# A change to a kernel

A Trainium2 kernel in raw Bass. Each change is traced through the code before it is run; then its result is given, and at the end why.

## The inputs

From the reference program:

~~~python
D_MODEL = 1024
BATCH = 1
SEQ = 256
DEPTH = 2
DEC_BATCH = 8
DEC_SEQ = 4
PAST_LEN = 2048
PAGE_SIZE = 128
N_A_LAYERS = DEPTH // 2
N_B_LAYERS = DEPTH - N_A_LAYERS
N_DENSE = (DEPTH + 1) // 2
N_MOE = DEPTH // 2
CONV_CH = D_MODEL
CONV_W = 31
HEAD_DIM = 64
N_HEADS = D_MODEL // HEAD_DIM
N_KV_HEADS = 4
GROUP = N_HEADS // N_KV_HEADS
WINDOW = 128
BLOCK = WINDOW
NUM_BUCKETS = 32
MAX_DISTANCE = 128
D_FF = 2816
N_EXPERTS = 8
TOP_K = 2
D_FF_EXPERT = 3584
EPS = 1e-6
kernel_name = 'yoco_conformer_swa_sink_moe_step'
_drawn_inputs = setup_inputs
def setup_inputs(seed: int = 0) -> dict:
    key = jax.random.key(seed)
    ks = iter(jax.random.split(key, 40))
    def nrm(shape, scale):
        return jax.random.normal(next(ks), shape, jnp.float32) * scale
    def gain(shape):
        return 1.0 + nrm(shape, 0.02)
    HD = N_HEADS * HEAD_DIM
    return {
        'x_prompt': nrm((BATCH, SEQ, D_MODEL), 1.0),
        'x_sample': nrm((DEC_BATCH, DEC_SEQ, D_MODEL), 1.0),
        'state_conv': nrm((N_A_LAYERS, DEC_BATCH, CONV_W - 1, CONV_CH), 0.5),
        'cache_k_win': nrm((DEC_BATCH, WINDOW, N_KV_HEADS, HEAD_DIM), 1.0),
        'cache_v_win': nrm((DEC_BATCH, WINDOW, N_KV_HEADS, HEAD_DIM), 1.0),
        'g_conv_norm': gain((N_A_LAYERS, D_MODEL)),
        'w_pw1': nrm((N_A_LAYERS, D_MODEL, 2 * CONV_CH), D_MODEL ** -0.5),
        'b_pw1': nrm((N_A_LAYERS, 2 * CONV_CH), 0.02),
        'w_dw': nrm((N_A_LAYERS, CONV_W, CONV_CH), CONV_W ** -0.5),
        'b_dw': nrm((N_A_LAYERS, CONV_CH), 0.02),
        'g_ln': gain((N_A_LAYERS, CONV_CH)),
        'b_ln': nrm((N_A_LAYERS, CONV_CH), 0.02),
        'w_pw2': nrm((N_A_LAYERS, CONV_CH, D_MODEL), CONV_CH ** -0.5),
        'b_pw2': nrm((N_A_LAYERS, D_MODEL), 0.02),
        'g_kv_norm': gain((D_MODEL,)),
        'w_kv': nrm((D_MODEL, 2 * N_KV_HEADS * HEAD_DIM), D_MODEL ** -0.5),
        'g_k_norm': gain((HEAD_DIM,)),
        'g_attn_norm': gain((N_B_LAYERS, D_MODEL)),
        'w_q': nrm((N_B_LAYERS, D_MODEL, HD), D_MODEL ** -0.5),
        'g_q_norm': gain((N_B_LAYERS, HEAD_DIM)),
        'sinks': nrm((N_B_LAYERS, N_HEADS), 1.0),
        'w_o': nrm((N_B_LAYERS, HD, D_MODEL), HD ** -0.5),
        'rel_bias': nrm((NUM_BUCKETS, N_HEADS), 0.5),
        'g_ffn_norm': gain((N_DENSE, D_MODEL)),
        'w_gate': nrm((N_DENSE, D_MODEL, D_FF), D_MODEL ** -0.5),
        'w_up': nrm((N_DENSE, D_MODEL, D_FF), D_MODEL ** -0.5),
        'w_down': nrm((N_DENSE, D_FF, D_MODEL), D_FF ** -0.5),
        'g_moe_norm': gain((N_MOE, D_MODEL)),
        'w_router': nrm((N_MOE, D_MODEL, N_EXPERTS), D_MODEL ** -0.5),
        'w_e_gate': nrm((N_MOE, N_EXPERTS, D_MODEL, D_FF_EXPERT), D_MODEL ** -0.5),
        'w_e_up': nrm((N_MOE, N_EXPERTS, D_MODEL, D_FF_EXPERT), D_MODEL ** -0.5),
        'w_e_down': nrm((N_MOE, N_EXPERTS, D_FF_EXPERT, D_MODEL), D_FF_EXPERT ** -0.5),
    }
def setup_inputs(seed=0):
    import zlib
    import numpy as np
    out = dict(_drawn_inputs(seed))
    spreads = {}
    factors = {'g_kv_norm': 8.09,
     'g_attn_norm': 27.073,
     'g_q_norm': 35.761,
     'sinks': 18.446,
     'g_ffn_norm': 3.633,
     'b_ln': 2.754,
     'g_moe_norm': 8.0}
    for name, (base, spread) in spreads.items():
        noise = np.random.default_rng([zlib.crc32(name.encode()), seed]).standard_normal(out[name].shape)
        drawn = base * np.exp(spread * noise) if base else spread * noise
        out[name] = __import__('jax').numpy.asarray(drawn.astype(out[name].dtype))
    for name, factor in factors.items():
        out[name] = (out[name] * factor).astype(out[name].dtype)
    return out
~~~

## The kernel

This version passes the check below. Parts that the changes do not touch are left out, as marked.

~~~python
from contextlib import ExitStack
import numpy as np
import concourse.bass as bass
from concourse import mybir
F32 = mybir.dt.float32
F32R = mybir.dt.float32r
I32 = mybir.dt.int32
ALU = mybir.AluOpType
ACT = mybir.ActivationFunctionType
AX = mybir.AxisListType
P = 128
D = 1024
KT_D = D // P
SEQ, NB, DS = 256, 8, 4
NS = NB * DS
T = SEQ + NS
TT = [(0, 128), (128, 128), (256, NS)]
CW = 31
HD, NH, NKV, GR = 64, 16, 4, 4
WIN = 128
FF, FE, NE, TOP_K = 2816, 3584, 8, 2
FT = FF // P
FH = FT // 2
EPS = 1e-6
MASKED = -1e30
UNIT = 2048
BPU = UNIT // P
CH = 256
NCH = FE // CH
UPE = 3 * NCH
LAND, RING = 6, 4
RAW = 4
SLOTS = 128
PASSES = -(-T // SLOTS)
GATES_AT = KT_D + 2
NOT_HERE = 4096.0
PE_CONV = 3
POOL_CONV = 1
DVE_CONV = KT_D - PE_CONV
TAPS_BETWEEN = 6
TAPS = 8
GROUPS = [range(a, min(a + TAPS, CW)) for a in range(0, CW, TAPS)]
DOWN_UNITS = -(-KT_D * FH // BPU)
U_PW1 = 0
U_PW2 = U_PW1 + KT_D
U_GU = [U_PW2 + KT_D // 2, 0]
U_DOWN = [U_GU[0] + FH, 0]
U_GU[1] = U_DOWN[0] + DOWN_UNITS
U_DOWN[1] = U_GU[1] + FH
U_K = U_DOWN[1] + DOWN_UNITS
U_V = U_K + 1
U_Q = U_V + 1
U_O = U_Q + KT_D // 2
DENSE = U_O + KT_D // 2
DOWN_LAST = KT_D * FH - BPU * (DOWN_UNITS - 1)
VEC = {}
# ... lines 57 to 62 left out
NVEC = _at
CON = {}
# ... lines 65 to 69 left out
NCON = _at
NREL = 33
RLEN = 384
def build(nc, io):
    with ExitStack() as ctx:
        def sb(name, shape, dt=F32, stack=ctx):
            return stack.enter_context(nc.sbuf_tensor(name, shape, dt))
        def sem(name):
            return ctx.enter_context(nc.semaphore(name))
        bank = [ctx.enter_context(nc.psum_tensor(f"bank{i}", [P, 512], F32)) for i in range(8)]
        STAT, MEAN = bank[7], bank[6]
# ... lines 81 to 83 left out
        X = sb("X", [P, KT_D, T])
# ... lines 85 to 93 left out
        def phase(*tensors):
            phases[0] += 1
            with ExitStack() as stack:
                return [sb(f"{n}_{phases[0]}", s, dt, stack) for n, s, dt in tensors]
# ... lines 98 to 113 left out
        bias, S, pT, SS, bias_o = phase(
            *attn, ("bias", [P, 2, GR, 2 * P], F32), ("S", [P, 2, GR * 2 * P], F32),
            ("pT", [P, 2, 512], F32), ("SS", [P, 4, WIN + NS], F32), ("bias_o", [P, 4, NB, DS], F32))[8:]
        raw_flat = raw[:].rearrange("p a t -> p (a t)")
        QZ = raw_flat[:, 0:16 * 64].rearrange("p (n b r) -> p n b r", n=2, b=NB)
        bias_c = raw_flat[:, 1024:1024 + WIN]
        bias_n = small[:, 0, 28:28 + DS]
        r_tok = small[:, 1, 28:31]
        pTc = sq[:].rearrange("p a t -> p (a t)")[:, 0:512]
        pTn = stats[:].rearrange("p a t -> p (a t)")[0:NS, 0:512]
        moe = [("d_hi0", [P, UNIT], F32R), ("d_hi1", [P, UNIT], F32R),
               ("d_lo0", [P, UNIT], F32R), ("d_lo1", [P, UNIT], F32R),
               ("oe_hi", [SLOTS, D], F32R), ("oe_lo", [SLOTS, D], F32R), ("pick", [P, 3, SLOTS], F32),
               ("PT", [SLOTS, T], F32R), ("tok", [P, 3, 2], F32), ("slot_row", [SLOTS, 1], I32),
               ("slot_gate", [SLOTS, 1], F32), ("slot_of", [P, 3, PASSES * NE + 1], F32),
               ("gate_of", [P, 3, PASSES * NE + 1], F32), ("lg", [P, 6, 3, NE], F32), ("rt", [P, 3], F32),
               ("cmp", [P, 2, 3, NE, NE], F32), ("top", [P, 16], F32), ("trips", [1, 2], I32)]
        (d_hi0, d_hi1, d_lo0, d_lo1, oe_hi, oe_lo, pick, PT, tok, slot_row, slot_gate, slot_of, gate_of, lg, rt,
         cmp_, top, trips, xe_hi, xe_lo, xt, silu_g, he, heT_hi, heT_lo) = phase(
            *moe, ("xe_hi", [P, D], F32R), ("xe_lo", [P, D], F32R), ("xt", [SLOTS, D], F32),
            ("silu_g", [P, CH], F32), ("he", [SLOTS, CH], F32), ("heT_hi", [P, CH], F32R), ("heT_lo", [P, CH], F32R))
        Hm, H_tok, zero_row = phase(*moe, ("Hm", [P, KT_D, T], F32), ("H_tok", [P, 3, D], F32),
                                    ("zero_row", [1, D], F32))[-3:]
        d_hi, d_lo = [d_hi0, d_hi1], [d_lo0, d_lo1]
        def v(name, k=0, n=1):
            a = VEC[name][0] + k
            return vec[:, a:a + n]
        def c(name):
            return con[:, CON[name][0]:CON[name][1]]
        ident = c("ident")
# ... lines 144 to 172 left out
        in_bias = [sem("in_bias0"), sem("in_bias1")]
        sc_done, s_ready, nm_ready, es_arg, p_ready, pn_ready = (
            sem(n) for n in ("sc_done", "s_ready", "nm_ready", "es_arg", "p_ready", "pn_ready"))
        pT_done, pT_ready, pv_done, o_hi_ready, o_ready = (
            sem(n) for n in ("pT_done", "pT_ready", "pv_done", "o_hi_ready", "o_ready"))
        kq_copied = sem("kq_copied")
        qz_zero, kq_scaled, rt_done, rt_ready = (sem(n) for n in ("qz_zero", "kq_scaled", "rt_done", "rt_ready"))
        qz_ready, kc_ready, in_bias_s = sem("qz_ready"), sem("kc_ready"), sem("in_bias_s")
        wo_done, x_attn = sem("wo_done"), sem("x_attn")
        hm_ready, lg_done, lg_ready, htok_done, htok_ready, ex_ready, sel_ready, pos_done, route_ready = (
            sem(n) for n in ("hm_ready", "lg_done", "lg_ready", "htok_done", "htok_ready", "ex_ready",
                             "sel_ready", "pos_done", "route_ready"))
        h_stored, rt_inverse, htok_scaled, rows_placed, rows_ready, gates_ready, xt_ready, oe_hi_ready, zero_made, pick_zero, zero_stored, rows_seen = (
            sem(n) for n in ("h_stored", "rt_inverse", "htok_scaled", "rows_placed", "rows_ready", "gates_ready",
                             "xt_ready", "oe_hi_ready", "zero_made", "pick_zero",
                             "zero_stored", "rows_seen"))
        P_ready, gathered, xe_hi_ready, xe_ready, PT_done, PT_ready = (
            sem(n) for n in ("P_ready", "gathered", "xe_hi_ready", "xe_ready", "PT_done", "PT_ready"))
        esilu_ready, he_ready, heT_done, heT_hi_ready, heT_ready = (
            sem(n) for n in ("esilu_ready", "he_ready", "heT_done", "heT_hi_ready", "heT_ready"))
        oe_ready, y_done, y_added = (
            sem(n) for n in ("oe_ready", "y_done", "y_added"))
        stored, conv_stored, kv_stored = sem("stored"), sem("conv_stored"), sem("kv_stored")
        STEPS = [(0, 0), (0, 1), (1, 0), (1, 1), None, (2, 0), (2, 1), (3, 0), (3, 1)]
        TURNS = [0]
        for _step in STEPS:
            TURNS.append(TURNS[-1] + (2 if _step is None else _step[1] + 1))
        owner = [i for i in range(len(STEPS)) for _ in range(TURNS[i + 1] - TURNS[i])]
        OUT_STEPS = [i for i, _step in enumerate(STEPS) if _step is None or _step[0] % 2 == 1]
        FIRST_UNITS = [(0, 0), (0, 1), (1, 0), (1, 1)]
        def sample_out(rows, ng, i):
            return bank[6][rows, 256 * ng:256 * ng + 256].rearrange("p (b i g t) -> p i g b t", b=NB, i=2, g=GR)[:, i]
        def sample_rows(dst, rows, ng):
            return dst[rows, GR * ng:GR * ng + GR, SEQ:T].rearrange("p g (b t) -> p g b t", b=NB)
        def h_number(a, k):
            return KT_D * a + k if a < 3 else 3 * KT_D + 2 * k + (a - 3)
        def toeplitz(head, n_heads, rows, first, cols):
            per_head = P * RLEN
            return bass.AP(tensor=io["rel_rows"].tensor, offset=head * per_head + first,
                           ap=[[RLEN - 1, rows], [per_head, n_heads], [1, cols]])
        h_rows = nc.dram_tensor("h_rows", [T + 1, D], F32, kind="Internal").ap()
        block = ctx.enter_context(nc.Block())
        @block.sync
        def _(sp):
# ... lines 217 to 246 left out
            for half in range(2):
                sp.wait_ge(y_added, n_trips * KT_D + 4 * (half + 1))
                sp.dma_start(io["y"][:, 4 * half:4 * half + 4, :], X[:, 4 * half:4 * half + 4, :]).then_inc(stored, 16)
            sp.wait_ge(stored, 32)
# ... lines 251 to 253 left out
        def _(pe):
            def mm3(out, w, x, start, stop):
                pe.matmul(out, w[0], x[0], start=start, stop=False)
                pe.matmul(out, w[0], x[1], start=False, stop=False)
                return pe.matmul(out, w[1], x[0], start=False, stop=stop)
            def wblock(n, i):
                a, b = i * P, (i + 1) * P
                return w_hi[n % RING][:, a:b], w_lo[n % RING][:, a:b]
            def H(k, a=0, b=T):
                return H_hi[:, k, a:b], H_lo[:, k, a:b]
            def G(k):
                return G_hi[:, k, :], G_lo[:, k, :]
            def wait_h(a, k):
                m = h_number(a, k)
                pe.wait_ge(h_ready[m % 2], m // 2 + 1)
            def mean_part(q, k):
                pe.wait_ge(sq_ready, KT_D * q + k + 1)
                pe.matmul(STAT[:, 0:T], c("mean_d"), sq[:, k % 2, :], start=(k == 0),
                          stop=(k == KT_D - 1)).then_inc(sq_summed, 1)
# ... lines 273 to 378 left out
            def head_mean(i):
                pe.wait_ge(kq_sq, i + 1)
                if i >= 2:
                    pe.wait_ge(kq_sd, i - 1)
                pe.matmul(bank[4 + i % 2][:, 0:T], c("mean_head"), sq[:, i % 2, :], start=True,
                          stop=True).then_inc(kq_ms, 1)
# ... lines 385 to 496 left out
            def route_sums(k):
                pe.wait_ge(sq_ready, KT_D * 4 + k + 1)
                pe.wait_ge(hm_ready, k + 1)
                if k == 0:
                    pe.wait_ge(pick_zero, 1)
                    pe.matmul(STAT[:, 0:32], ident, pick[:, 0, 0:32], start=True, stop=False)
                for i, (t0, nt) in enumerate(TT):
# ... lines 504 to 509 left out
                if k == KT_D - 1:
                    pe.matmul(STAT[:, 0:32], ident, pick[:, 0, 0:32], start=False, stop=True).then_inc(lg_done, 1)
            def to_tokens(k):
                if k >= 4:
                    pe.wait_ge(htok_ready, 3)
                for i, (t0, nt) in enumerate(TT):
                    last = pe.transpose(bank[4 + i][0:nt, P * (k % 4):P * (k % 4) + P], Hm[:, k, t0:t0 + nt], ident)
                if k % 4 == 3:
                    last.then_inc(htok_done, 1)
# ... lines 519 to 543 left out
                    m = TT[j][1]
                    pe.matmul(STAT[0:nt, 32 + NE * i:32 + NE * i + NE], (c("before") if j == i else c("ones"))[0:m, 0:nt],
                              sel[0:m, j, :], start=(j == 0), stop=(j == i))
            for j in range(3):
                m = TT[j][1]
                last = pe.matmul(STAT[:, 64:64 + NE], c("ones")[0:m, :], sel[0:m, j, :], start=(j == 0), stop=(j == 2))
            last.then_inc(pos_done, 1)
            def gather(trip, h):
                pe.wait_ge(xt_ready, 16 * (trip + 1))
                for k in range(4):
                    last = pe.transpose(bank[4 + h][:, P * k:P * k + P], xt[:, (4 * h + k) * P:(4 * h + k + 1) * P], ident)
                last.then_inc(gathered, 1)
            def slot_rows(out):
                for j, (t0, nt) in enumerate(TT):
                    last = pe.matmul(out[:, 0:2], pick[0:nt, j, :], tok[0:nt, j, :], start=(j == 0), stop=(j == 2))
                last.then_inc(rows_placed, 1)
            def turn_picks():
                for j, (t0, nt) in enumerate(TT):
                    last = pe.transpose(bank[7][:, t0:t0 + nt], pick[0:nt, j, :], ident[0:nt, 0:nt])
                last.then_inc(PT_done, 1)
            pe.wait_ge(P_ready, 1)
            slot_rows(bank[0])
            pe.wait_ge(htok_ready, 6)
            gather(0, 0)
            gather(0, 1)
            pe.wait_ge(route_ready, 1)
            n_trips = pe.value_load(trips[0:1, 1:2], min_val=NE, max_val=PASSES * NE)
            def back(trip, k, out=bank[7], banks=1):
                pe.wait_ge(oe_ready, trip * 2 + 2)
                pe.wait_ge(PT_ready, trip + 1)
                if k >= banks:
                    pe.wait_ge(y_added, trip * KT_D + (k - banks + 1))
                if banks == 1 and k == 0:
                    pe.wait_ge(gates_ready, trip + 1)
                pe.matmul(out[:, 0:T], oe_hi[:, P * k:P * k + P], PT[:, :], start=True, stop=False)
                pe.matmul(out[:, 0:T], oe_lo[:, P * k:P * k + P], PT[:, :], start=False, stop=True).then_inc(y_done, 1)
            with pe.Fori(0, n_trips) as trip:
                def gate_up(ch, h):
                    n = DENSE + 2 * ch + h
                    pe.wait_ge(split, trip * (2 * NCH) + n + 1)
                    for k in range(4):
                        kk = 4 * h + k
                        last = mm3(bank[ch % 2][:, :], (xe_hi[:, kk * P:kk * P + P], xe_lo[:, kk * P:kk * P + P]),
                                   (w_hi[n % RING][:, 512 * k:512 * k + 512], w_lo[n % RING][:, 512 * k:512 * k + 512]),
                                   kk == 0, kk == KT_D - 1)
                    last.then_inc(used, 1)
                def turn(ch):
                    pe.wait_ge(he_ready, trip * NCH + ch + 1)
                    for k in range(2):
                        last = pe.transpose(bank[6][:, P * k:P * k + P], he[:, P * k:P * k + P], ident)
                    last.then_inc(heT_done, 1)
                def down(ch):
                    pe.wait_ge(heT_ready, trip * NCH + ch + 1)
                    if ch == 0:
                        pe.wait_ge(oe_ready, trip * 2 + 2)
                    pe.wait_ge(d_split, trip * NCH + ch + 1 + 2)
                    for h in range(2):
                        for k in range(2):
                            a = D * k + 512 * h
                            last = mm3(bank[2 + h][:, :], (heT_hi[:, P * k:P * k + P], heT_lo[:, P * k:P * k + P]),
                                       (d_hi[ch % 2][:, a:a + 512], d_lo[ch % 2][:, a:a + 512]),
                                       ch == 0 and k == 0, ch == NCH - 1 and k == 1)
                    last.then_inc(d_used, 1)
                pe.wait_ge(xe_ready, trip * 2 + 1)
                gate_up(0, 0)
                pe.wait_ge(xe_ready, trip * 2 + 2)
                gate_up(0, 1)
                for ch in range(NCH):
                    if ch + 1 < NCH:
                        gate_up(ch + 1, 0)
                        turn(ch)
                        gate_up(ch + 1, 1)
                    else:
                        with pe.If(trip < n_trips - 1):
                            gather(trip + 1, 0)
                        turn(ch)
                        with pe.If(trip < n_trips - 1):
                            gather(trip + 1, 1)
                    down(ch)
                    if 1 <= ch <= KT_D:
                        back(trip, ch - 1)
                    if ch == GATES_AT:
                        pe.wait_ge(y_added, trip * KT_D + KT_D)
                        turn_picks()
                    if ch == GATES_AT + 1:
                        with pe.If(trip < n_trips - 1):
                            pe.wait_ge(P_ready, trip + 2)
                            pe.wait_ge(PT_ready, trip + 2)
                            slot_rows(bank[7])
            for k in range(KT_D):
                back(n_trips, k, bank[4 + k % 4], 4)
        @block.scalar
        def _(act):
            act.dma_start(con[:], io["con"]).then_inc(in_con, 16)
            act.dma_start(vec[:], io["vec"]).then_inc(in_vec, 16)
            n_hi = 0
            def hi_to(m):
                nonlocal n_hi
                while n_hi < min(m, DENSE):
                    n = n_hi
                    act.wait_ge(landed[n % LAND], 16 * (n // LAND + 1))
                    if n >= RING:
                        act.wait_ge(used, n - RING + 1)
                    cols = DOWN_LAST * P if n in (U_DOWN[0] + DOWN_UNITS - 1, U_DOWN[1] + DOWN_UNITS - 1) else UNIT
                    act.copy(w_hi[n % RING][:, 0:cols], land[n % LAND][:, 0:cols]).then_inc(hi_done, 1)
                    n_hi += 1
            def square(q, src, k):
                if KT_D * q + k >= 2:
                    act.wait_ge(sq_summed, KT_D * q + k - 1)
                act.activation(sq[:, k % 2, :], src[:, k, :], ACT.Square).then_inc(sq_ready, 1)
            def root(q):
                act.wait_ge(sq_summed, KT_D * (q + 1))
                act.activation(sd[:], STAT[:, 0:T], ACT.Sqrt, bias=c("eps")).then_inc(sd_ready, 1)
            def h_hi(a, k, dst):
                m = h_number(a, k)
                act.wait_ge(raw_ready, m + 1)
                act.copy(dst[:, k, :], raw[:, m % RAW, :]).then_inc(h_hi_ready, 1)
            for k in range(KT_D):
                act.wait_ge(in_x[k // 2], 16)
# ... lines 663 to 669 left out
            def tap(w):
                act.wait_ge(u_ready, 1)
                x, scale = Up[:, 0, w:w + SEQ], w_dw[:, 0, w:w + 1]
                if w == 0:
                    act.activation(C[:, 0, 0:SEQ], x, ACT.Identity, scale=scale, bias=v("b_dw", 0)).then_inc(tap_ready, 1)
                else:
                    if w > 4:
                        act.wait_ge(tap_added, w - 4)
                    act.activation(prod[:, w % 4, :], x, ACT.Identity, scale=scale).then_inc(tap_ready, 1)
# ... lines 679 to 718 left out
            for half in range(2):
                for i in range(FH):
# ... lines 721 to 725 left out
                    if half == 1:
                        act.wait_ge(down_done, KT_D)
                    act.copy(A_hi[:, f % (FH + 1), :], raw[:, f % RAW, :]).then_inc(a_hi_ready, 1)
                for d in range(KT_D):
                    hi_to(U_DOWN[half] + min(DOWN_UNITS, FH * d // BPU) + RING)
# ... lines 731 to 741 left out
            def head_copy(i):
                act.wait_ge(kq_done, i + 1)
                act.copy(K[:, i, :] if i < 2 else Q[:, i - 2, :], bank[i if i < 2 else (i - 2) % 4][:, 0:T]).then_inc(kq_copied, 1)
            def head_square(i):
                src = K[:, i, :] if i < 2 else Q[:, i - 2, :]
                act.wait_ge(kq_scaled, i + 1)
                if i >= 2:
                    act.wait_ge(kq_ms, i - 1)
                act.activation(sq[:, i % 2, :], src, ACT.Square).then_inc(kq_sq, 1)
            def head_root(i):
                act.wait_ge(kq_ms, i + 1)
                if i >= 2:
                    act.wait_ge(kq_ready, i - 1)
                act.activation(raw[:, 2 + i % 2, :], bank[4 + i % 2][:, 0:T], ACT.Sqrt, bias=c("eps")).then_inc(kq_sd, 1)
# ... lines 756 to 764 left out
            act.copy(r_tok[:, 0:2], bank[6][:, 0:2])
            act.copy(r_tok[0:NS, 2:3], bank[6][0:NS, 2:3]).then_inc(rt_ready, 1)
            act.wait_ge(rt_ready, 1)
            for i, (t0, nt) in enumerate(TT):
# ... lines 769 to 813 left out
            for s in range(len(STEPS)):
# ... lines 815 to 820 left out
                for m in range(TURNS[s], TURNS[s + 1]):
# ... lines 822 to 824 left out
                    if STEPS[s] is not None:
                        act.copy(pT[:, m % 2, :], bank[4 + m % 2][:, :]).then_inc(pT_ready, 1)
                    elif m == TURNS[s]:
                        act.copy(pTc, bank[4 + m % 2][:, :]).then_inc(pT_ready, 1)
                    else:
                        act.copy(pTn, bank[4 + m % 2][0:NS, :]).then_inc(pT_ready, 1)
                if s == 0:
                    act.wait_ge(kq_ready, 2 + KT_D)
# ... lines 833 to 839 left out
            def expert_hi(trip, ch, j):
                u = 3 * ch + j
                act.wait_ge(landed[(DENSE + u) % LAND], trip * (16 * UPE // LAND) + 16 * ((DENSE + u) // LAND + 1))
                if j < 2:
                    n = DENSE + 2 * ch + j
                    act.wait_ge(used, trip * (2 * NCH) + n - RING + 1)
                    act.copy(w_hi[n % RING][:], land[(DENSE + u) % LAND][:]).then_inc(hi_done, 1)
                else:
                    act.wait_ge(d_used, trip * NCH + ch + 1)
                    act.copy(d_hi[ch % 2][:], land[(DENSE + u) % LAND][:]).then_inc(d_hi_done, 1)
            def h_tok(h):
                if h == 0:
                    act.wait_ge(kv_stored, 80)
                act.wait_ge(htok_done, h + 1)
                if h == 1:
                    act.wait_ge(rt_inverse, 1)
                for i, (t0, nt) in enumerate(TT):
                    if h == 0:
                        act.copy(H_tok[0:nt, i, 0:512], bank[4 + i][0:nt, :]).then_inc(htok_ready, 1)
                    else:
                        act.activation(H_tok[0:nt, i, 512:1024], bank[4 + i][0:nt, :], ACT.Identity,
                                       scale=rt[0:nt, i:i + 1]).then_inc(htok_ready, 1)
            for k in range(KT_D):
                act.wait_ge(x_attn, k + 1)
# ... lines 864 to 868 left out
            act.wait_ge(lg_done, 1)
            act.activation(rt[:], STAT[:, 0:3], ACT.Sqrt, bias=c("eps")).then_inc(sd_ready, 1)
            act.wait_ge(lg_ready, 1)
            act.activation(lg[:, 2], lg[:, 3], ACT.Exp).then_inc(ex_ready, 1)
            h_tok(1)
            act.wait_ge(htok_scaled, 3)
            act.wait_ge(htok_ready, 6)
            for i, (t0, nt) in enumerate(TT):
                act.dma_start(h_rows[t0:t0 + nt, :], H_tok[0:nt, i, :]).then_inc(h_stored, 16)
            expert_hi(0, *FIRST_UNITS[3])
            expert_hi(0, 0, 2)
            expert_hi(0, 1, 2)
            act.wait_ge(route_ready, 1)
            n_trips = act.value_load(trips[0:1, 1:2], min_val=NE, max_val=PASSES * NE)
            def xe_split(first, h):
                act.wait_ge(gathered, first + h + 1)
                act.copy(xe_hi[:, 512 * h:512 * h + 512], bank[4 + h][:, :]).then_inc(xe_hi_ready, 1)
            xe_split(0, 0)
            xe_split(0, 1)
            with act.Fori(0, n_trips) as trip:
                for ch in range(NCH):
                    act.wait_ge(used, trip * (2 * NCH) + DENSE + 2 * ch + 2)
                    act.activation(silu_g[:], bank[ch % 2][:, 0:CH], ACT.Silu).then_inc(esilu_ready, 1)
                    if ch == GATES_AT + 1:
                        act.wait_ge(PT_done, trip + 1)
                        act.copy(PT[:, :], bank[7][:, 0:T]).then_inc(PT_ready, 1)
                    if 2 <= ch + 1 < NCH:
                        expert_hi(trip, ch + 1, 2)
                    elif ch + 1 == NCH:
                        with act.If(trip < n_trips - 1):
                            xe_split((trip + 1) * 2, 0)
                    act.wait_ge(heT_done, trip * NCH + ch + 1)
                    act.wait_ge(d_used, trip * NCH + ch + 2)
                    act.copy(heT_hi[:], bank[6][:, 0:CH]).then_inc(heT_hi_ready, 1)
                    if ch + 2 < NCH:
                        expert_hi(trip, ch + 2, 0)
                        expert_hi(trip, ch + 2, 1)
                    elif ch + 2 == NCH:
# ... lines 907 to 915 left out
                act.wait_ge(d_used, trip * NCH + NCH + 2)
                act.wait_ge(gates_ready, trip + 1)
                for h in range(2):
                    act.activation(oe_hi[:, 512 * h:512 * h + 512], bank[2 + h][:, :], ACT.Identity,
                                   scale=slot_gate[:, 0:1]).then_inc(oe_hi_ready, 1)
                with act.If(trip < n_trips - 1):
                    expert_hi(trip, NCH + 1, 2)
        @block.vector
        def _(dve):
            count = [0]
            def seq(ins):
                count[0] += 1
                ins.then_inc(dve_seq, 1)
                dve.wait_ge(dve_seq, count[0])
            n_lo = 0
            def lo_to(m):
                nonlocal n_lo
                while n_lo < min(m, DENSE):
                    n = n_lo
                    cols = DOWN_LAST * P if n in (U_DOWN[0] + DOWN_UNITS - 1, U_DOWN[1] + DOWN_UNITS - 1) else UNIT
                    dve.wait_ge(hi_done, n + 1)
                    dve.tensor_tensor(w_lo[n % RING][:, 0:cols], land[n % LAND][:, 0:cols],
                                      w_hi[n % RING][:, 0:cols].bitcast(F32), ALU.subtract).then_inc(split, 1)
                    n_lo += 1
            def inverse_root(q):
                dve.wait_ge(sd_ready, q + 1)
                dve.reciprocal(rr[:], sd[:]).then_inc(rr_ready, 1)
                dve.wait_ge(rr_ready, q + 1)
            def h_lo_odd(a, k, hi, lo):
                m = h_number(a, k)
                dve.wait_ge(h_hi_ready, m + 1)
                dve.tensor_tensor(lo[:, k, :], raw[:, m % RAW, :], hi[:, k, :].bitcast(F32),
                                  ALU.subtract).then_inc(h_ready[1], 1)
            def gained(a, gain, k):
                m = h_number(a, k)
                dve.wait_ge(h_ready[m % 2], m // 2 - 1)
                dve.tensor_scalar(raw[:, m % RAW, :], X[:, k, :], v(gain, k), None, ALU.mult).then_inc(raw_ready, 1)
            seq(dve.memset(Up[:, :, 0:CW - 1], 0.0))
            dve.wait_ge(in_vec, 16)
# ... lines 955 to 957 left out
            for k in range(KT_D):
# ... lines 959 to 961 left out
                dve.scalar_tensor_tensor(out=raw[:, m % RAW, :], in0=X[:, k, :], scalar=v("g_conv", k), in1=rr[:],
                                         op0=ALU.mult, op1=ALU.mult).then_inc(raw_ready, 1)
                if k % 2 and k >= 3:
                    h_lo_odd(0, k - 2, H_hi, H_lo)
# ... lines 966 to 968 left out
            def tap(j, w):
# ... lines 970 to 985 left out
                if w == CW - 1:
                    dve.wait_ge(dve_seq, count[0])
                    dve.tensor_tensor(C[:, j, 0:SEQ], C[:, j, 0:SEQ], odd[:], ALU.add).then_inc(c_ready, 1)
            def sample_conv(j):
                out = C[:, j, SEQ:T]
                dve.wait_ge(win_ready, j + 1)
                seq(dve.tensor_reduce(out.rearrange("p (b t) -> p b t", b=NB), win[:], AX.X, ALU.add))
                dve.tensor_scalar(out, out, v("b_dw", j), None, ALU.add).then_inc(cs_ready, 1)
            taps = [(j, w) for j in range(POOL_CONV, DVE_CONV) for w in range(CW)]
            dve.wait_ge(in_state, 16)
            dve.wait_ge(in_dw, 16)
            for j in range(KT_D):
# ... lines 998 to 1004 left out
                dve.scalar_tensor_tensor(out=Up[:, j, CW - 1:CW - 1 + SEQ], in0=bank[2 * (j % 2)][:, 0:SEQ],
                                         scalar=v("b_a", j), in1=gate_s[:, j % 2, 0:SEQ],
                                         op0=ALU.add, op1=ALU.mult).then_inc(u_ready, 1)
                if j == 1:
                    dve.wait_ge(rel_sum, 1)
# ... lines 1010 to 1084 left out
            def head_norm(i, out, gain):
                dve.wait_ge(kq_sd, i + 1)
                seq(dve.reciprocal(raw[:, i % 2, :], raw[:, 2 + i % 2, :]))
                dve.scalar_tensor_tensor(out=out, in0=out, scalar=gain, in1=raw[:, i % 2, :],
                                         op0=ALU.mult, op1=ALU.mult).then_inc(kq_ready, 1)
# ... lines 1090 to 1102 left out
            def soft_args(s):
                sm = small[:, s % 2, :]
                dve.wait_ge(sc_done, s + 1)
                if STEPS[s] is None:
# ... lines 1107 to 1118 left out
                    seq(dve.tensor_scalar(sm[:, 0:4], sm[:, 0:4], v("sink_row"), None, ALU.max))
                    dve.tensor_scalar(sm[:, 4:8], sm[:, 0:4], -1.0, None, ALU.mult).then_inc(nm_ready, 1)
                    dve.wait_ge(nm_ready, s + 1)
                    dve.tensor_scalar(sm[:, 12:16], sm[:, 4:8], v("sink_row"), None, ALU.add).then_inc(es_arg, 1)
                    return
                n, b = STEPS[s]
# ... lines 1125 to 1138 left out
                seq(dve.tensor_tensor(sm[:, 0:4], sm[:, 0:4], v("sinks", GR * n, GR), ALU.max))
                dve.tensor_scalar(sm[:, 4:8], sm[:, 0:4], -1.0, None, ALU.mult).then_inc(nm_ready, 1)
                dve.tensor_tensor(sm[:, 12:16], v("sinks", GR * n, GR), sm[:, 0:4],
                                  ALU.subtract).then_inc(es_arg, 1)
# ... lines 1143 to 1183 left out
            def expert_lo(trip, ch, j):
                n, slot = DENSE + 2 * ch + j, (DENSE + 3 * ch + j) % LAND
                dve.wait_ge(hi_done, trip * (2 * NCH) + n + 1)
                dve.tensor_tensor(w_lo[n % RING][:], land[slot][:], w_hi[n % RING][:].bitcast(F32),
                                  ALU.subtract).then_inc(split, 1)
            dve.wait_ge(kv_stored, 80)
            dve.memset(oe_hi[:].bitcast(F32), 0.0).then_inc(oe_ready, 1)
            dve.memset(oe_lo[:].bitcast(F32), 0.0).then_inc(oe_ready, 1)
            dve.memset(pick[:], 0.0).then_inc(pick_zero, 1)
            dve.memset(PT[:].bitcast(F32), 0.0).then_inc(PT_ready, 1)
            dve.memset(zero_row[:], 0.0).then_inc(zero_made, 1)
            seq(dve.tensor_reduce(top[:, 13:14], c("before"), AX.X, ALU.add))
            for i, (t0, nt) in enumerate(TT):
                dve.tensor_scalar(tok[:, i, 0:1], top[:, 13:14], float(T - t0 - (P - 1)), None, ALU.add)
            for d in range(KT_D):
                dve.wait_ge(wo_done, d + 1)
                dve.tensor_tensor(X[:, d, :], bank[d % 4][:, 0:T], X[:, d, :], ALU.add).then_inc(x_attn, 1)
                dve.wait_ge(x_attn, d + 1)
                dve.tensor_scalar(Hm[:, d, :], X[:, d, :], v("g_moe", d), None, ALU.mult).then_inc(hm_ready, 1)
                if d % 2 and d < KT_D - 1:
                    expert_lo(0, *FIRST_UNITS[d // 2])
            LG, SEL, EX, DIFF, TMP, COMB = (lg[:, i] for i in range(6))
            dve.wait_ge(sd_ready, 5)
            dve.reciprocal(rt[:], rt[:]).then_inc(rt_inverse, 1)
            dve.wait_ge(rt_inverse, 1)
            dve.wait_ge(lg_done, 1)
            seq(dve.tensor_tensor(LG, STAT[:, 8:8 + 3 * NE].rearrange("p (i e) -> p i e", i=3),
# ... lines 1211 to 1231 left out
            dve.tensor_tensor(TMP[:, 0:2, :], TMP[:, 0:2, :], STAT[:, 32:32 + 2 * NE].rearrange("p (i e) -> p i e", i=2), ALU.add)
            seq(dve.tensor_tensor(TMP[0:NS, 2, :], TMP[0:NS, 2, :], STAT[0:NS, 32 + 2 * NE:32 + 3 * NE], ALU.add))
            for p in range(PASSES):
                dve.tensor_copy(gate_of[:, :, NE * p:NE * p + NE], COMB)
                last = dve.tensor_scalar(slot_of[:, :, NE * p:NE * p + NE], TMP, -float(SLOTS * p), None, ALU.add)
            seq(last)
            def place(t):
                dve.tensor_copy(tok[:, :, 1:2], gate_of[:, :, bass.ds(t, 1)])
                for i, (t0, nt) in enumerate(TT):
                    last = dve.tensor_scalar(pick[0:nt, i, :], c("iota")[0:nt, :], slot_of[0:nt, i, bass.ds(t, 1)],
                                             None, ALU.is_equal)
                last.then_inc(P_ready, 1)
            def slot_row_of(n, src):
                dve.wait_ge(rows_placed, n)
                dve.tensor_scalar(slot_row[:], src[:, 0:1], -1.0, float(T), ALU.mult, ALU.add).then_inc(rows_ready, 1)
            place(0)
            slot_row_of(1, bank[0])
            dve.tensor_copy(slot_gate[:], bank[0][:, 1:2]).then_inc(gates_ready, 1)
            seq(dve.tensor_reduce(top[:, 8:9], STAT[:, 64:64 + NE], AX.X, ALU.max))
            seq(dve.tensor_scalar(top[:, 9:10], top[:, 8:9], SLOTS + 0.5, 1.0, ALU.is_gt, ALU.add))
            seq(dve.tensor_scalar(top[:, 10:11], top[:, 8:9], 2 * SLOTS + 0.5, None, ALU.is_gt))
            seq(dve.tensor_tensor(top[:, 11:12], top[:, 9:10], top[:, 10:11], ALU.add))
            seq(dve.tensor_scalar(top[:, 12:13], top[:, 11:12], float(NE), None, ALU.mult))
            dve.tensor_copy(trips[0:1, 0:2], top[0:1, 11:13]).then_inc(route_ready, 1)
            dve.wait_ge(route_ready, 1)
            n_trips = dve.value_load(trips[0:1, 1:2], min_val=NE, max_val=PASSES * NE)
            def xe_rest(first, h):
                dve.wait_ge(xe_hi_ready, first + h + 1)
                dve.tensor_tensor(xe_lo[:, 512 * h:512 * h + 512], bank[4 + h][:, :],
                                  xe_hi[:, 512 * h:512 * h + 512].bitcast(F32), ALU.subtract).then_inc(xe_ready, 1)
            def add_back(trip, k, src=bank[7]):
                dve.wait_ge(y_done, trip * KT_D + k + 1)
                dve.tensor_tensor(X[:, k, :], src[:, 0:T], X[:, k, :], ALU.add).then_inc(y_added, 1)
            def expert_down_lo(trip, ch):
                slot = (DENSE + 3 * ch + 2) % LAND
                dve.wait_ge(d_hi_done, trip * NCH + ch + 1)
                dve.tensor_tensor(d_lo[ch % 2][:], land[slot][:], d_hi[ch % 2][:].bitcast(F32),
                                  ALU.subtract).then_inc(d_split, 1)
            expert_lo(0, *FIRST_UNITS[3])
            expert_down_lo(0, 0)
            xe_rest(0, 0)
            xe_rest(0, 1)
            expert_down_lo(0, 1)
            with dve.Fori(0, n_trips) as trip:
                for ch in range(NCH):
                    dve.wait_ge(esilu_ready, trip * NCH + ch + 1)
                    dve.tensor_tensor(he[:], silu_g[:], bank[ch % 2][:, CH:2 * CH], ALU.mult).then_inc(he_ready, 1)
                    if 2 <= ch + 1 < NCH:
                        expert_down_lo(trip, ch + 1)
                    if ch == GATES_AT + 1:
                        with dve.If(trip < n_trips - 1):
                            dve.wait_ge(PT_done, trip + 1)
                            place(trip + 1)
                    if ch == NCH - 1:
                        with dve.If(trip < n_trips - 1):
                            xe_rest((trip + 1) * 2, 0)
                    dve.wait_ge(heT_hi_ready, trip * NCH + ch + 1)
                    dve.tensor_tensor(heT_lo[:], bank[6][:, 0:CH], heT_hi[:].bitcast(F32),
                                      ALU.subtract).then_inc(heT_ready, 1)
                    if ch + 2 < NCH:
                        expert_lo(trip, ch + 2, 0)
                        expert_lo(trip, ch + 2, 1)
                    elif ch + 2 == NCH:
                        with dve.If(trip < n_trips - 1):
                            expert_lo(trip, ch + 2, 0)
                            expert_lo(trip, ch + 2, 1)
                    else:
                        with dve.If(trip < n_trips - 1):
                            xe_rest((trip + 1) * 2, 1)
                            expert_lo(trip, ch + 2, 0)
                            expert_down_lo(trip, NCH)
                            expert_lo(trip, ch + 2, 1)
                    if 1 <= ch <= KT_D:
                        add_back(trip, ch - 1)
                    if ch == GATES_AT + 2:
                        with dve.If(trip < n_trips - 1):
                            slot_row_of(trip + 2, bank[7])
                for h in range(2):
                    dve.wait_ge(oe_hi_ready, trip * 2 + h + 1)
                    dve.scalar_tensor_tensor(out=oe_lo[:, 512 * h:512 * h + 512], in0=bank[2 + h][:, :],
                                             scalar=slot_gate[:, 0:1], in1=oe_hi[:, 512 * h:512 * h + 512].bitcast(F32),
                                             op0=ALU.mult, op1=ALU.subtract).then_inc(oe_ready, 1)
                with dve.If(trip < n_trips - 1):
                    dve.wait_ge(oe_ready, trip * 2 + 4)
                    dve.tensor_copy(slot_gate[:], bank[7][:, 1:2]).then_inc(gates_ready, 1)
                    expert_down_lo(trip, NCH + 1)
            for k in range(KT_D):
                add_back(n_trips, k, bank[4 + k % 4])
        @block.gpsimd
        def _(pool):
            def h_lo_even(a, tiles, hi, lo):
                for k in tiles:
                    pool.wait_ge(h_hi_ready, h_number(a, k) + 1)
                    pool.tensor_tensor(lo[:, k, :], raw[:, h_number(a, k) % RAW, :], hi[:, k, :].bitcast(F32),
                                       ALU.subtract).then_inc(h_ready[0], 1)
            def diagonals(m):
                for g, taps in enumerate(GROUPS):
                    if m >= 1:
                        pool.wait_ge(diag_used, len(GROUPS) * (m - 1) + g + 1)
                    pool.tensor_tensor(diag[:, g, 0:len(taps), :],
                                       ident.unsqueeze(1).to_broadcast([P, len(taps), P]),
                                       w_dw[:, DVE_CONV + m, taps[0]:taps[-1] + 1].unsqueeze(2).to_broadcast(
                                           [P, len(taps), P]), ALU.mult).then_inc(diag_ready, 1)
            pool.dma_start(w_dw[:], io["w_dw"]).then_inc(in_dw, 16)
            pool.dma_start(relb[:], io["relb"]).then_inc(in_rel, 16)
# ... lines 1337 to 1343 left out
            def add_tap(w):
                pool.wait_ge(tap_ready, w + 1)
                if w >= 2:
                    pool.wait_ge(tap_added, w - 1)
                out = C[:, 0, 0:SEQ]
                pool.tensor_tensor(out, out, prod[:, w % 4, :], ALU.add).then_inc(cg_ready if w == CW - 1 else tap_added, 1)
            for j in range(KT_D):
                pool.wait_ge(u_ready, j + 1)
# ... lines 1352 to 1356 left out
                pool.tensor_tensor(win[:], windows, w_dw[:, j, :].unsqueeze(1).unsqueeze(1).to_broadcast(
                    [P, NB, DS, CW]), ALU.mult).then_inc(win_ready, 1)
                for w in range(max(4 * j, 1), min(4 * j + 4, CW)):
                    add_tap(w)
# ... lines 1361 to 1379 left out
            for i in range(2 + KT_D):
                dst = K[:, i, :] if i < 2 else Q[:, i - 2, :]
                pool.wait_ge(kq_copied, i + 1)
                pool.tensor_tensor(dst, dst, rr[:], ALU.mult).then_inc(kq_scaled, 1)
            pool.wait_ge(kq_ready, 2 + KT_D)
            pool.memset(QZ, 0.0).then_inc(qz_zero, 1)
# ... lines 1386 to 1400 left out
            def gather_rows(trip):
                pool.wait_ge(rows_ready, trip + 1)
                pool.sem_inc(rows_seen, 1)
                pool.indirect_dma_start(xt[:], None, h_rows[:, :],
                                        bass.IndirectOffsetOnAxis(ap=slot_row[:, 0:1], axis=0)).then_inc(xt_ready, 16)
            pool.sem_inc(d_split, 2)
            pool.wait_ge(zero_made, 1)
            pool.dma_start(h_rows[T:T + 1, :], zero_row[:]).then_inc(zero_stored, 16)
            pool.wait_ge(rt_inverse, 1)
            for i, (t0, nt) in enumerate(TT):
                pool.wait_ge(htok_ready, i + 1)
                pool.tensor_scalar(H_tok[0:nt, i, 0:512], H_tok[0:nt, i, 0:512], rt[0:nt, i:i + 1], None,
                                   ALU.mult).then_inc(htok_scaled, 1)
            pool.wait_ge(h_stored, 48)
            pool.wait_ge(zero_stored, 16)
            gather_rows(0)
            pool.wait_ge(route_ready, 1)
# ... lines 1418 to 1420 left out
def _t5_bucket(dist):
    n = np.maximum(dist, 0)
    exact = 16
    large = exact + (np.log(np.maximum(n, 1) / exact) / np.log(128 / exact) * (32 - exact)).astype(np.int32)
    return np.where(n < exact, n, np.minimum(large, 31)).astype(np.int32)
def _constants():
    con = np.zeros((P, NCON), np.float32)
    def put(name, a):
        lo, hi = CON[name]
        con[:, lo:hi] = a
# ... lines 1431 to 1448 left out
def _blocks(w):
    r, n = w.shape
    return w.reshape(r // P, P, n // P, P).transpose(0, 2, 1, 3)
def _layout(i):
    f = {k: np.asarray(a) for k, a in i.items()}
    ch = lambda a: a.reshape(KT_D, P).T
    x = np.concatenate([f["x_prompt"].reshape(SEQ, D), f["x_sample"].reshape(NS, D)])
    x = x.reshape(T, KT_D, P).transpose(2, 1, 0)
    parts = {
# ... lines 1458 to 1460 left out
        "g_moe": ch(f["g_moe_norm"]), "g_k": np.tile(f["g_k_norm"], 2)[:, None],
        "g_q": np.tile(f["g_q_norm"][0], 2)[:, None],
        "sink_row": np.tile(np.repeat(f["sinks"][0], DS), 2)[:, None],
        "sinks": np.tile(f["sinks"][0][None, :], (P, 1)),
# ... lines 1465 to 1504 left out
OUTS = {"y": [P, KT_D, T], "conv_p": [P, KT_D, CW - 1], "conv_s": [P, KT_D, NB, DS + CW - 1],
        "k_p": [P, 2, WIN], "k_s": [P, 2, NB, WIN + DS], "v_p": [WIN, 256], "v_s": [NB, WIN, 256]}
def kernel(**inputs):
# ... lines 1508 to 1511 left out
    io = {n[3:]: nc.dram_tensor(n, list(a.shape), F32, kind="ExternalInput").ap() for n, a in arrays.items()}
    for n, shape in OUTS.items():
        io[n] = nc.dram_tensor(f"out_{n}", shape, F32, kind="ExternalOutput").ap()
    io["rel_rows"] = nc.dram_tensor("rel_rows", [NH * P * RLEN], F32, kind="Internal").ap()
# ... lines 1516 to 1526 left out
~~~

## The check

Each version is built for the chip and then run in the instruction-level simulator with its race detector on. The run must end, and the outputs must be finite and agree with the reference within bounds. A version can fail by a data race, a semaphore race, a deadlock, NaN or inf, wrong values, a read of memory that it has not written, or a refusal by the build. The simulator fills memory that was never written with NaN and refuses most reads of bytes that still belong to an earlier tile. The race detector takes semaphore waits and drains, with what follows from them, as order. Queue order serves between TensorE's matmuls and transposes, except in the row-tile case below; on another engine it does not order a compute instruction's write after an earlier compute instruction's read, whatever the distance. It also counts as data races, when nothing orders them, two engines on one PSUM bank and 32-partition quadrant, reads included; two matmuls from different row tiles of one tiling mode into one bank and quadrant; and two Pool instructions in which different Q7 cores both read or both write the same 16 partitions, the cores being counted from each operand's start partition. A wait on an engine's compute instruction covers its earlier compute instructions. Most reads of SBUF or PSUM bytes last written under another tensor's name are refused, padding included.

## Change 1, to the kernel above

~~~diff
--- before.py
+++ after.py
@@ -32,7 +32,8 @@
 RAW = 4
 SLOTS = 128
 PASSES = -(-T // SLOTS)
-GATES_AT = KT_D + 2
+TURN_AT = 3
+SCATTER_AT = KT_D + 2
 NOT_HERE = 4096.0
 PE_CONV = 3
 POOL_CONV = 1
@@ -125,10 +126,10 @@
                ("d_lo0", [P, UNIT], F32R), ("d_lo1", [P, UNIT], F32R),
                ("oe_hi", [SLOTS, D], F32R), ("oe_lo", [SLOTS, D], F32R), ("pick", [P, 3, SLOTS], F32),
                ("PT", [SLOTS, T], F32R), ("tok", [P, 3, 2], F32), ("slot_row", [SLOTS, 1], I32),
-               ("slot_gate", [SLOTS, 1], F32), ("slot_of", [P, 3, PASSES * NE + 1], F32),
+               ("slot_gate", [SLOTS, 1], F32), ("next_gate", [SLOTS, 1], F32), ("slot_of", [P, 3, PASSES * NE + 1], F32),
                ("gate_of", [P, 3, PASSES * NE + 1], F32), ("lg", [P, 6, 3, NE], F32), ("rt", [P, 3], F32),
                ("cmp", [P, 2, 3, NE, NE], F32), ("top", [P, 16], F32), ("trips", [1, 2], I32)]
-        (d_hi0, d_hi1, d_lo0, d_lo1, oe_hi, oe_lo, pick, PT, tok, slot_row, slot_gate, slot_of, gate_of, lg, rt,
+        (d_hi0, d_hi1, d_lo0, d_lo1, oe_hi, oe_lo, pick, PT, tok, slot_row, slot_gate, next_gate, slot_of, gate_of, lg, rt,
          cmp_, top, trips, xe_hi, xe_lo, xt, silu_g, he, heT_hi, heT_lo) = phase(
             *moe, ("xe_hi", [P, D], F32R), ("xe_lo", [P, D], F32R), ("xt", [SLOTS, D], F32),
             ("silu_g", [P, CH], F32), ("he", [SLOTS, CH], F32), ("heT_hi", [P, CH], F32R), ("heT_lo", [P, CH], F32R))
@@ -182,10 +183,10 @@
         hm_ready, lg_done, lg_ready, htok_done, htok_ready, ex_ready, sel_ready, pos_done, route_ready = (
             sem(n) for n in ("hm_ready", "lg_done", "lg_ready", "htok_done", "htok_ready", "ex_ready",
                              "sel_ready", "pos_done", "route_ready"))
-        h_stored, rt_inverse, htok_scaled, rows_placed, rows_ready, gates_ready, xt_ready, oe_hi_ready, zero_made, pick_zero, zero_stored, rows_seen = (
+        h_stored, rt_inverse, htok_scaled, rows_placed, rows_ready, gates_ready, xt_ready, oe_hi_ready, zero_made, pick_zero, zero_stored, rows_seen, gate_kept = (
             sem(n) for n in ("h_stored", "rt_inverse", "htok_scaled", "rows_placed", "rows_ready", "gates_ready",
                              "xt_ready", "oe_hi_ready", "zero_made", "pick_zero",
-                             "zero_stored", "rows_seen"))
+                             "zero_stored", "rows_seen", "gate_kept"))
         P_ready, gathered, xe_hi_ready, xe_ready, PT_done, PT_ready = (
             sem(n) for n in ("P_ready", "gathered", "xe_hi_ready", "xe_ready", "PT_done", "PT_ready"))
         esilu_ready, he_ready, heT_done, heT_hi_ready, heT_ready = (
@@ -555,11 +556,12 @@
                 last.then_inc(gathered, 1)
             def slot_rows(out):
                 for j, (t0, nt) in enumerate(TT):
-                    last = pe.matmul(out[:, 0:2], pick[0:nt, j, :], tok[0:nt, j, :], start=(j == 0), stop=(j == 2))
+                    last = pe.matmul(out[:, 0:2], pick[0:nt, j, :], tok[0:nt, j, :],
+                                     start=(j == 0), stop=(j == 2))
                 last.then_inc(rows_placed, 1)
             def turn_picks():
                 for j, (t0, nt) in enumerate(TT):
-                    last = pe.transpose(bank[7][:, t0:t0 + nt], pick[0:nt, j, :], ident[0:nt, 0:nt])
+                    last = pe.transpose(bank[4][:, t0:t0 + nt], pick[0:nt, j, :], ident[0:nt, 0:nt])
                 last.then_inc(PT_done, 1)
             pe.wait_ge(P_ready, 1)
             slot_rows(bank[0])
@@ -615,6 +617,7 @@
                         gate_up(ch + 1, 1)
                     else:
                         with pe.If(trip < n_trips - 1):
+                            pe.wait_ge(PT_ready, trip + 2)
                             gather(trip + 1, 0)
                         turn(ch)
                         with pe.If(trip < n_trips - 1):
@@ -622,14 +625,12 @@
                     down(ch)
                     if 1 <= ch <= KT_D:
                         back(trip, ch - 1)
-                    if ch == GATES_AT:
-                        pe.wait_ge(y_added, trip * KT_D + KT_D)
+                    if ch == TURN_AT:
                         turn_picks()
-                    if ch == GATES_AT + 1:
+                    if ch == TURN_AT + 3:
                         with pe.If(trip < n_trips - 1):
                             pe.wait_ge(P_ready, trip + 2)
-                            pe.wait_ge(PT_ready, trip + 2)
-                            slot_rows(bank[7])
+                            slot_rows(bank[5])
             for k in range(KT_D):
                 back(n_trips, k, bank[4 + k % 4], 4)
         @block.scalar
@@ -889,9 +890,10 @@
                 for ch in range(NCH):
                     act.wait_ge(used, trip * (2 * NCH) + DENSE + 2 * ch + 2)
                     act.activation(silu_g[:], bank[ch % 2][:, 0:CH], ACT.Silu).then_inc(esilu_ready, 1)
-                    if ch == GATES_AT + 1:
+                    if ch == SCATTER_AT:
                         act.wait_ge(PT_done, trip + 1)
-                        act.copy(PT[:, :], bank[7][:, 0:T]).then_inc(PT_ready, 1)
+                        act.wait_ge(y_done, trip * KT_D + KT_D)
+                        act.copy(PT[:, :], bank[4][:, 0:T]).then_inc(PT_ready, 1)
                     if 2 <= ch + 1 < NCH:
                         expert_hi(trip, ch + 1, 2)
                     elif ch + 1 == NCH:
@@ -1243,10 +1245,12 @@
                 last.then_inc(P_ready, 1)
             def slot_row_of(n, src):
                 dve.wait_ge(rows_placed, n)
+                dve.tensor_copy(next_gate[:], src[:, 1:2]).then_inc(gate_kept, 1)
                 dve.tensor_scalar(slot_row[:], src[:, 0:1], -1.0, float(T), ALU.mult, ALU.add).then_inc(rows_ready, 1)
             place(0)
             slot_row_of(1, bank[0])
-            dve.tensor_copy(slot_gate[:], bank[0][:, 1:2]).then_inc(gates_ready, 1)
+            dve.wait_ge(gate_kept, 1)
+            dve.tensor_copy(slot_gate[:], next_gate[:]).then_inc(gates_ready, 1)
             seq(dve.tensor_reduce(top[:, 8:9], STAT[:, 64:64 + NE], AX.X, ALU.max))
             seq(dve.tensor_scalar(top[:, 9:10], top[:, 8:9], SLOTS + 0.5, 1.0, ALU.is_gt, ALU.add))
             seq(dve.tensor_scalar(top[:, 10:11], top[:, 8:9], 2 * SLOTS + 0.5, None, ALU.is_gt))
@@ -1278,7 +1282,7 @@
                     dve.tensor_tensor(he[:], silu_g[:], bank[ch % 2][:, CH:2 * CH], ALU.mult).then_inc(he_ready, 1)
                     if 2 <= ch + 1 < NCH:
                         expert_down_lo(trip, ch + 1)
-                    if ch == GATES_AT + 1:
+                    if ch == TURN_AT + 1:
                         with dve.If(trip < n_trips - 1):
                             dve.wait_ge(PT_done, trip + 1)
                             place(trip + 1)
@@ -1303,9 +1307,9 @@
                             expert_lo(trip, ch + 2, 1)
                     if 1 <= ch <= KT_D:
                         add_back(trip, ch - 1)
-                    if ch == GATES_AT + 2:
+                    if ch == TURN_AT + 4:
                         with dve.If(trip < n_trips - 1):
-                            slot_row_of(trip + 2, bank[7])
+                            slot_row_of(trip + 2, bank[5])
                 for h in range(2):
                     dve.wait_ge(oe_hi_ready, trip * 2 + h + 1)
                     dve.scalar_tensor_tensor(out=oe_lo[:, 512 * h:512 * h + 512], in0=bank[2 + h][:, :],
@@ -1313,7 +1317,8 @@
                                              op0=ALU.mult, op1=ALU.subtract).then_inc(oe_ready, 1)
                 with dve.If(trip < n_trips - 1):
                     dve.wait_ge(oe_ready, trip * 2 + 4)
-                    dve.tensor_copy(slot_gate[:], bank[7][:, 1:2]).then_inc(gates_ready, 1)
+                    dve.wait_ge(gate_kept, trip + 2)
+                    dve.tensor_copy(slot_gate[:], next_gate[:]).then_inc(gates_ready, 1)
                     expert_down_lo(trip, NCH + 1)
             for k in range(KT_D):
                 add_back(n_trips, k, bank[4 + k % 4])
~~~

### Trace

1. Hunks in order.
- Constants: `GATES_AT` (10) becomes `TURN_AT = 3` and `SCATTER_AT = 10`.
- `moe`: `next_gate` `[SLOTS, 1]` F32 follows `slot_gate` and is added to the unpacking.
- Semaphores: `gate_kept` added to names and strings.
- PE: `slot_rows` is rewrapped; `turn_picks` writes bank 4 instead of 7.
- PE loop: `PT_ready >= trip + 2` before `gather(trip + 1, 0)`; `turn_picks` at ch 3 without its `y_added` wait; `slot_rows(bank[5])` at ch 6 without its `PT_ready` wait.
- ACT: the PT copy moves from ch 11 to ch 10, reads bank 4, and waits `y_done`.
- DVE: `slot_row_of` also copies the gate to `next_gate`; `slot_gate` is filled from it; `place` moves to ch 4, `slot_row_of` to ch 7 with bank 5.

2. Names and shapes. `NCH` = 3584/256 = 14, so ch runs 0..13 and every new position exists. The `moe` list has 19 entries, with `next_gate` after `slot_gate` in both list and unpacking. The second phase takes `[-3:]`, so its prefix shifts equally. `gate_kept` is thirteenth on both sides. The growth is one small column; the attention layout beneath is left out, so its exact overlap cannot be formed. `next_gate` is first written by `slot_row_of(1, bank[0])`, long after the attention.

3. Bank 4, write at ch 3. Could PE overwrite rows still being split? The readers are `xe_split` (ACT) and `xe_rest` (DVE). At the top of each trip, PE waits `xe_ready, trip * 2 + 1` and `+ 2`; `xe_ready` is incremented by the DVE subtraction, itself after `xe_hi_ready`. Trip 0 needs 1 and 2, trip 1 needs 3 and 4. Both readers have therefore finished before ch 3, and likewise for bank 5 at ch 6.

4. Bank 4, read at ch 10. ACT waits `PT_done, trip + 1`, then copies 288 columns, which fit in a 512-column bank. No other code touches bank 4 from ch 3 to ch 13. The next writer is `gather(trip + 1, 0)`, after `PT_ready, trip + 2`: the memset gives 1, trip 0's copy gives 2. On the last trip, `back(n_trips, 0, bank[4], 4)` waits `PT_ready, n_trips + 1`. This closes both directions.

5. PT overwritten while `back` reads it? The old order came from ACT waiting on `PT_done`, raised by a `turn_picks` that stood after `back(trip, 7)` on PE. Now `back(trip, 7)` runs at ch 8, its second matmul raises `y_done` to trip*8 + 8, and ACT waits for exactly that before the copy: 8, 16, and so on. No later matmul reads PT before the next trip, where `back` waits for `PT_ready, trip + 1` of that trip. For trip 0, PT is the zero memset. Ordered.

6. The removed `y_added` wait protected bank 7. Can `back(1, 0)` overwrite bank 7 before `add_back(0, 7)` has read it? For k = 0 there is no `y_added` wait. But it waits `oe_ready` 4, raised by DVE's `oe_lo` operations at the end of trip 0, after `add_back(0, 7)` at ch 8; a wait on an engine's compute instruction covers its earlier compute instructions. The same holds for the tail, where k = 3 uses bank 7. `oe_hi` being rewritten by ACT at the end of a trip follows its own `y_done` wait at ch 10; `oe_lo` follows DVE's `y_done` waits.

7. Pick and tok. `place(trip + 1)` at DVE ch 4 waits `PT_done, trip + 1`. That covers `turn_picks` at ch 3 and, earlier on PE, the preceding `slot_rows` which read tok and pick. Trip 0: `place(0)` and `slot_rows(bank[0])` precede. So `turn_picks` of trip t sees picks of t: `place(t)` was made in trip t-1, and PE waited `P_ready, t + 1` there. `slot_rows` at ch 6 waits `P_ready, trip + 2`, whose increment follows the tok copy. The picks are transposed before replacement and the right expert goes into PT.

8. Bank 5. `slot_rows` raises `rows_placed` to trip + 2; DVE at ch 7 calls `slot_row_of(trip + 2, bank[5])`, which waits for it. Two DVE reads follow. The next write is `gather(trip + 1, 1)`. It follows `gather(trip + 1, 0)`, which waits `xt_ready, 16 * (trip + 2)`, and that DMA is issued after `rows_ready, trip + 2`, incremented on the second DVE read. The Pool loop itself is left out, but `gather_rows` is printed. The chain covers the gate copy too.

9. Earlier gather. Is xt or `slot_row` replaced too soon, now at ch 7 rather than 12? xt for trip t was read by the transposes at the end of trip t-1, earlier on PE than the `slot_rows` whose `rows_placed` starts the new chain. The previous indirect DMA reads `slot_row`, and PE waited for its `xt_ready` before those transposes; `rows_placed` carries that to DVE. The DMA page of the Trainium skill says the full semaphore increment means the data has landed, and these waits are for full 16s.

10. `next_gate`. Write to read: `gate_kept` is 1 after the prologue and DVE waits 1; trip 0 raises it to 2 and the end waits `trip + 2` = 2. The VectorE page warns that same-engine read after write needs a wait; it is present. Read to write: the copy to `slot_gate` at the end of trip 0 against the rewrite at ch 7 of trip 1, both DVE, where queue order does not count. The copy raises `gates_ready` to 2; PE's `back(1, 0)` at ch 1 waits `gates_ready, trip + 1` = 2, then raises `y_done`; DVE's `add_back(1, 0)` waits 9. That is ahead of ch 7. The prologue copy against trip 0's ch 7 closes the same way with `gates_ready` 1.

11. `slot_gate`. Its rewrite follows `oe_ready, trip * 2 + 4`, which covers the DVE readers and, through `oe_hi_ready`, the ACT readers. The next trip's DVE reader waits on ACT, which waited `gates_ready`. Its value is the next expert's gate, saved before `gather` overwrote bank 5.

12. Deadlock, trip 0. PE in ch 3: `gate_up(4)`, `turn(3)`, `down(3)`, `back(2)` (needs `y_added` 2, from DVE ch 2), `turn_picks`. DVE in ch 4 emits `he` first, then waits `PT_done`, and `place` lets its heT step go on; PE's `down(4)` waits for that without holding back `PT_done`. PE ch 6 waits for a `place` finished at ch 4. DVE ch 7 does `add_back(6)` before `slot_row_of`, so PE's `back(7)` at ch 8 gets `y_added` 7. ACT ch 10 waits for PE ch 8. PE ch 13 waits for ACT ch 10 and the DMA. No cycle. On the last trip the guarded work is skipped on both PE and DVE, while `turn_picks` and the PT copy run on both sides.

13. Operand rules. `tensor_copy` from PSUM into `next_gate` is an FP32 read by VectorE, then an SBUF-to-SBUF copy; both are legal. The transposes go to PSUM in FP32 as before.

14. Weighing. No fault was found. The riskiest new access is the `next_gate` rewrite at ch 7 after a same-engine read, closed by `gates_ready` through PE's `back` to the `y_done` wait in `add_back`. Next is bank 4 being refilled by `gather`, closed by the new `PT_ready, trip + 2` wait. The remaining doubt is the unprinted attention layout beneath a slightly shifted phase. The forecast is a pass.

Verdict before the run: it passes the check (chance of passing: 89 in 100).

### Result

The version passed the check. It also gave the right result on a Trainium2 chip.

## Why change 1 passed

A near version failed with a data race:

~~~text
PsumBankConflict: PSUM bank conflict (core 0): DVE READ(bank7) and the earlier PE WRITE(bank7) both use PSUM bank 7, partitions 0-31, and nothing orders them: the earlier instruction is PE instruction #3362 and engine DVE is only synchronized with PE instructions through #3360.
Prior Instruction I-5132 :  PE Matmult out=[dt.float32@bank7_set+300:[[512, 128], [1, 2]]] in=[dt.float32@tok_5_set+2:[[6, 128], [1, 2]], dt.float32@pick_5_set+128:[[384, 128], [1, 128]]] start_tensor_calc=False stop_tensor_calc=False tile_size=(128, 128) tile_position=(0, 0) 
[cut]
~~~

From that version to this one (the hunks that bear on the fault; 5 others are left out):

~~~diff
--- before.py
+++ after.py
@@ -35,5 +35,4 @@
 TURN_AT = 3
 SCATTER_AT = KT_D + 2
-ROWS_AT = 300
 NOT_HERE = 4096.0
 PE_CONV = 3
@@ -556,7 +555,7 @@
                     last = pe.transpose(bank[4 + h][:, P * k:P * k + P], xt[:, (4 * h + k) * P:(4 * h + k + 1) * P], ident)
                 last.then_inc(gathered, 1)
-            def slot_rows():
+            def slot_rows(out):
                 for j, (t0, nt) in enumerate(TT):
-                    last = pe.matmul(bank[7][:, ROWS_AT:ROWS_AT + 2], pick[0:nt, j, :], tok[0:nt, j, :],
+                    last = pe.matmul(out[:, 0:2], pick[0:nt, j, :], tok[0:nt, j, :],
                                      start=(j == 0), stop=(j == 2))
                 last.then_inc(rows_placed, 1)
@@ -632,5 +631,5 @@
                         with pe.If(trip < n_trips - 1):
                             pe.wait_ge(P_ready, trip + 2)
-                            slot_rows()
+                            slot_rows(bank[5])
             for k in range(KT_D):
                 back(n_trips, k, bank[4 + k % 4], 4)
@@ -1309,5 +1310,5 @@
                     if ch == TURN_AT + 4:
                         with dve.If(trip < n_trips - 1):
-                            slot_row_of(trip + 2)
+                            slot_row_of(trip + 2, bank[5])
                 for h in range(2):
                     dve.wait_ge(oe_hi_ready, trip * 2 + h + 1)
~~~

The riskiest place is the early `slot_rows` at ch 6, moved into the chunks where `back` and `add_back` still use bank 7.

Here it writes `slot_rows(bank[5])`, and `slot_row_of(trip + 2, bank[5])` reads it after `rows_placed`. Bank 5's earlier readers are finished through `xe_ready`, and its next writer is `gather(trip + 1, 1)`.

The near version kept `bank[7][:, ROWS_AT:ROWS_AT + 2]`. The message names the PE write at `bank7_set+300` from `tok_5_set+2` and `pick_5_set+128`: the j = 1 matmul, #3362. DVE is synchronized only through #3360, likely the second matmul of `back(trip, 5)`, whose `y_done` lets `add_back(trip, 5)` read bank 7. The DVE instruction is not printed, so that partner is likely. PE's `P_ready` wait there covers the earlier `place`, not this read.

Columns 0 to 287 and 300 to 301 are disjoint, but the message and the Trainium skill's PSUM page both count bank and 32-partition quadrant, not address. That page says such overlap raises `PSUM_COLLISION` on trn2; no chip run of the near version is shown.

The old kernel used bank 7 too, at ch 11, after PE's `y_added, trip * KT_D + KT_D` wait at ch 10; that wait put it after every `add_back` read of the trip, and the `PT_ready` wait at ch 11 put it after ACT's PT copy.

The trace in hindsight. Step 8 decided it, with step 3: bank 5 is free of its `xe_ready` readers by ch 6, and its next write follows the DVE reads. The recount agrees: 19 `moe` entries, `gate_kept` thirteenth, `back(trip, 7)` at ch 8, `y_done` 9 for `add_back(1, 0)`.

The trace never says why bank 7 would be unsafe at ch 6, which is what the near version shows; its account of bank 5 still closes that risk. Steps 8 and 9 rest on the left-out Pool loop, and step 2 leaves the attention layout open. The simulator pass settles those doubts for this build; the separate chip run gave the right result.

To carry over. When a matmul into PSUM is moved earlier in a loop, check every other engine's access to that whole bank and quadrant at the new place, disjoint columns included, and that a wait on the writer covers the last reader.
